# A change to a kernel

A Trainium2 kernel in raw Bass. Each change is traced through the code before it is run; then its result is given, and at the end why.

## The inputs

From the reference program:

~~~python
D_MODEL = 1024
BATCH = 1
SEQ = 256
DEPTH = 2
N_MIXERS = 2
N_MLA_LAYERS = (DEPTH + 1) // 2
N_DIL_LAYERS = DEPTH // 2
MLA_HEADS = 16
MLA_NOPE = 64
MLA_ROPE = 32
MLA_QK = MLA_NOPE + MLA_ROPE
MLA_V = 64
Q_LORA = 3 * D_MODEL // 8
KV_LORA = D_MODEL // 4
MLA_IN = Q_LORA + KV_LORA + MLA_ROPE
ROPE_THETA = 10000.0
Q_BLOCK = 128
DIL_GROUPS = ((128, 1), (512, 4), (2048, 16))
N_DIL_GROUPS = len(DIL_GROUPS)
DIL_HEADS = 16
DIL_HEAD_DIM = 64
DIL_IN = N_DIL_GROUPS * 3 * DIL_HEADS * DIL_HEAD_DIM
N_BUCKETS = 32
MAX_DISTANCE = 1024
D_FF = 4 * D_MODEL
N_MOD = 6
EPS = 1e-6
DEPTH_2 = 1
CHUNK = 64
MIX_WIDTH = D_MODEL
LRU_WIDTH = MIX_WIDTH // 2
LRU_BLOCKS = 8
LRU_BLOCK = LRU_WIDTH // LRU_BLOCKS
CONV_WIDTH = 4
LRU_C = 8.0
ATT_WIDTH = MIX_WIDTH - LRU_WIDTH
ATT_HEADS = 8
ATT_HEAD_DIM = ATT_WIDTH // ATT_HEADS
LEFT_CHUNKS = 8
BAND_CHUNKS = LEFT_CHUNKS + 1
REL_CLIP = 128
MEM_LEN = 256
MEM_HEADS = 4
MEM_HEAD_DIM = D_MODEL // MEM_HEADS
PEER_HEADS = 8
N_KEYS = 128
def setup_inputs(seed=0):
    out = dict(first_inputs(seed))
    for name, value in second_inputs(seed + 1).items():
        if name != "x":
            out[name + "_2"] = value
    return out
def setup_inputs(seed=0):
    import zlib
    import numpy as np
    out = dict(_drawn_inputs(seed))
    spreads = {}
    factors = {'norm_mix': 4.784,
     'mla_g_qa': 8.0,
     'mla_g_kva': 3.97,
     'mla_g_q': 8.0,
     'mla_g_k': 8.0,
     'dil_g_q': 8.0,
     'dil_g_k': 8.0,
     'rel_bias': 2.779,
     'conv_b_2': 2.688,
     'gate_a_b_2': 8.0,
     'gate_x_b_2': 8.0,
     'norm_grp_a_2': 3.547,
     'norm_grp_b_2': 3.643,
     'norm_cross_2': 8.0,
     'norm_mem_2': 8.0,
     'norm_ffn_2': 23.756,
     'norm_final_2': 7.937}
    for name, (base, spread) in spreads.items():
        noise = np.random.default_rng([zlib.crc32(name.encode()), seed]).standard_normal(out[name].shape)
        drawn = base * np.exp(spread * noise) if base else spread * noise
        out[name] = jnp.asarray(drawn.astype(out[name].dtype))
    for name, factor in factors.items():
        out[name] = (out[name] * factor).astype(out[name].dtype)
    return out
~~~

## The kernel

This version passes the check below. Parts that the changes do not touch are left out, as marked.

~~~python
from collections import deque
from contextlib import ExitStack
from itertools import chain
import numpy as np
import concourse.bass as bass
from concourse import mybir
ALU = mybir.AluOpType
ACT = mybir.ActivationFunctionType
F32 = mybir.dt.float32
I32 = mybir.dt.int32
U32 = mybir.dt.uint32
AX = mybir.AxisListType
# ... lines 13 to 41 left out
class Engine:
    def __init__(self, e):
        self.e, self.known = e, {}
    def wait_ge(self, sem, value):
        if value > self.known.get(id(sem), 0):
            self.known[id(sem)] = value
            self.e.wait_ge(sem, value)
# ... lines 49 to 52 left out
        return 0
class Sems:
# ... lines 55 to 60 stand in the diff
    def add(name, n, cols=1024, first=0):
        out.extend((name, first + i, cols) for i in range(n))
    add("mla_w_in", 4)
    add("mla_w_in", 2, 640, 4)
    add("mla_w_qb", 6, 768)
    add("mla_w_kvb", 4)
# ... lines 67 to 77 stand in the diff
    add("w_in_2v", 4)
    add("w_mem_k", 8)
# ... lines 80 to 85 left out
    add("ev", 128)
    return out
# ... lines 88 to 98 stand in the diff
    def sb(name, cols, dt=F32, where=ctx):
        count[0] += 1
        return where.enter_context(nc.sbuf_tensor(f"{name}_{count[0]}", [128, cols], dt))[:]
# ... lines 102 to 112 left out
    b.psum = ctx.enter_context(nc.psum_tensor("psum", [128, 8, 512], F32))
# ... lines 114 to 119 left out
    m.hh = pair("mla_h", 2048, s)
    m.ntmp = sb("ntmp", 768, where=s)
    with ExitStack() as early:
        m.first = sb("first", 16 * UNIT, where=early)
# ... lines 124 to 142 left out
    m.work = m.sqh
# ... lines 144 to 146 left out
    for layer in range(2):
        s = ExitStack()
        m = Bufs()
        m.hh = pair("mlp_h", 2048, s)
        m.sq = sb("mlp_sq", 2048, where=s)
# ... lines 152 to 156 left out
        b.mlp.append(m)
        s.close()
    m = b.dil = Bufs()
    s = ExitStack()
# ... lines 161 to 170 stand in the diff
        m.ot = sb("ot", 768, where=early)
# ... lines 172 to 178 stand in the diff
    m.memT = pair("memT", 2048, keep)
    m.memx = sb("memx", 2048, where=keep)
# ... lines 181 to 183 left out
    m.sq = sb("mix_sq", 2048, where=s)
    m.hh = pair("mix_h", 2048, s)
# ... lines 186 to 210 left out
    m.at = sb("at", 1024, where=s)
    m.work = sb("mix_work", 3072, where=s)
# ... lines 213 to 217 left out
    m.hh = pair("cross_h", 2048, s)
    m.sq = sb("cross_sq", 2048, where=s)
# ... lines 220 to 223 left out
    m.work = sb("cross_work", 3072, where=s)
# ... lines 225 to 227 left out
    lent.close()
    m = b.peer = Bufs()
# ... lines 230 to 236 stand in the diff
    m.qP = tail[2][:, 0:4096].rearrange("p (z t) -> p z t", z=16)
    m.sc = tail[6][:, 0:4096].rearrange("p (t z n) -> p t z n", t=2, z=16)
# ... lines 239 to 251 left out
        m.hh = pair("peer_h", 2048, t)
    with ExitStack() as t:
        m.one = [sb("one", 1024, where=t).rearrange("p (s t n) -> p s t n", s=2, t=4) for _ in range(4)]
# ... lines 255 to 264 left out
def vc(b, name, i, n=1):
    a, m = VEC[name]
    return b.vec[:, a + i:a + i + n]
def sp(pair, k, n=256, a=0, w=None):
    return [x[:, k * n + a:k * n + a + (n - a if w is None else w)] for x in pair]
# ... lines 270 to 273 left out
def tensor_program(e, b, S, at):
# ... lines 275 to 277 left out
    ident, ones, blk = cc(b, "ident"), cc(b, "ones"), cc(b, "blk")
    def take(*name):
        i, sem, key = free.popleft()
        if sem is not None:
            pe.wait_ge(sem, at[key])
        at[("bank",) + name] = i
        return b.psum[:, i, :]
    def give(*name, sem, key):
        free.append((at[("bank",) + name], sem, key))
    def mm(o, l, r, start, stop, mark=None, loose=False):
        i = e.matmul(o, l, r, start=start, stop=stop, skip_group_check=loose)
        if mark:
            i.then_inc(S.pe, 1)
            n[0] += 1
            at[mark] = n[0]
    def mm3(o, l, r, start, stop, unit=False, loose=False):
        e.matmul(o, l[0], r[0], start=start, stop=False, skip_group_check=loose)
        e.matmul(o, l[0], r[1], start=False, stop=False, skip_group_check=loose)
        i = e.matmul(o, l[1], r[0], start=False, stop=stop, skip_group_check=loose)
        if unit:
            i.then_inc(S.unit, 1)
    def tr(o, i, mark=None):
# ... lines 300 to 304 left out
    def weights(name, blk_):
        u = UNIT_OF[name, blk_]
        pe.wait_ge(S.lo, u + 1)
        return u % NSPLIT
    def wsp(j, a, m):
        return [b.wh[j][:, a:a + m], b.wl[j][:, a:a + m]]
# ... lines 311 to 315 left out
    def project(tag, name, m, src, src_at, out_sem, first=0, after=None):
        for c in range(m // 128):
# ... lines 318 to 326 left out
            if c % 2:
                give(tag, c // 2, sem=out_sem, key=(tag, "out", c // 2))
            if after:
                after(c)
    def tok_units(tag, name, first, src, src_at, width, out_sem):
        ps = take(tag)
# ... lines 333 to 341 left out
        give(tag, sem=out_sem, key=(tag, "out"))
# ... lines 343 to 356 left out
        ps = take(tag, "sum")
# ... lines 358 to 360 left out
        give(tag, "sum", sem=S.act, key=(tag, "ms"))
# ... lines 362 to 364 left out
        ps = b.psum[:, at["bank", tag, "total"], :]
# ... lines 366 to 376 left out
        project(tag, name, 1024, src, src_at, S.dve, after=after)
        square_sums(tag, 3, ring)
    def attention(tag, nh, scores, vals, dv, ptb, sbuf, out_sem, beside=None):
# ... lines 380 to 393 left out
        def s3(h):
            g = h % per
            if g == 0:
                take(tag, "o", h // per)
            ps = b.psum[:, at["bank", tag, "o", h // per], :]
            pe.wait_ge(S.act, at[tag, "probT", h])
            w = min(dv, 128)
            for x in range(dv // w):
                r, c = divmod(g * dv + x * w, 128)[::-1]
                for kb in range(2):
                    mm(ps[r:r + w, c * 256:c * 256 + 256], vals(h, kb)[:, x * w:(x + 1) * w],
                       ptb[:, h % 3, kb * 256:kb * 256 + 256], kb == 0, kb == 1,
                       mark=(tag, "pv", h) if kb == 1 and x == dv // w - 1 else None)
            if g == per - 1:
                give(tag, "o", h // per, sem=out_sem, key=(tag, "out", h // per))
# ... lines 409 to 415 left out
    def mla():
# ... lines 417 to 423 left out
        for s in range(6):
# ... lines 425 to 431 left out
            give("qb", s, sem=S.act, key=("qb", "out", s))
        for s in range(4):
            j = weights("mla_w_kvb", s)
            pe.wait_ge(S.dve, at["latT", "out", 4])
            for t in range(2):
# ... lines 437 to 445 left out
                give("kvb", s, t, sem=S.dve, key=("kvb", "v", s, t))
        def turned(key, x3, c0):
            ps = take(key + "T", c0)
            pe.wait_ge(S.pool, at["head", key, c0 // 8, "pool"])
            pe.wait_ge(S.dve, at["head", key, c0 // 8, "dve"])
# ... lines 451 to 454 left out
            give(key + "T", c0, sem=S.act if key == "q" else S.dve, key=(key + "T", "out", c0))
        q3, k3 = m.q_tok, m.k_tok.rearrange("p t h n -> p t (h n)")
        for key, x3 in (("q", q3), ("k", k3)):
# ... lines 458 to 470 left out
        work = m.work.rearrange("p (z b n) -> p z b n", z=2, b=3)
        attention("mla", 16, scores, lambda h, kb: m.v_tok[:, kb, h, :], 64, work[:, 1], work[:, 0], S.dve)
        residual("mla_o", "mla_w_o", m.hh, lambda k: (S.dve, ("mla", "out", k // 2)), m.sqh)
    def mlp(layer, norm):
# ... lines 475 to 477 left out
        acc = [take(tag, 2, i) for i in range(4)]
# ... lines 479 to 484 left out
        for c2 in range(4):
            give(tag, 2, c2, sem=S.dve, key=((tag, 2), "out", c2))
            square_sums((tag, 2), c2, m.rbf)
    def bias(t):
# ... lines 489 to 491 left out
        for gq in range(8):
            ps = take("bias", t, gq)
            for half in range(2):
# ... lines 495 to 507 left out
                at["bias", "half", t, gq, half] = n[0]
            give("bias", t, gq, sem=S.dve, key=("bias", "out", t, gq))
            if gq // 4 == t:
                for half in range(2):
                    give("bias", t, gq, half, sem=S.dve, key=("bias", "own out", t, gq, half))
            yield
        yield
    def dilated():
# ... lines 516 to 545 stand in the diff
            r0 = half * 64
            ps = take("ds", u)
            pe.wait_ge(S.dve, at["dqk", "out", c, 2])
            for g in range(3):
                q = m.qk[r0:r0 + 64, c % 2, 2 * g, tile]
                k = m.qk[r0:r0 + 64, c % 2, 2 * g + 1, slice(0, 256) if g == 0 else tile]
                o = ps[:, 0:256] if g == 0 else ps[:, 128 + g * 128:256 + g * 128]
                mm(o, q, k, True, True, mark=("dil", "scores", u) if g == 2 else None)
            give("ds", u, sem=S.dve, key=("dil", "biased", u))
        def s2(u):
            ps = take("dt", u)
            pe.wait_ge(S.dve, at["dil", "prob", u])
            for kb in range(4):
                tr(ps[:, kb * 128:kb * 128 + 128], wk[u % 3][:, kb * 128:kb * 128 + 128],
                   mark=("dil", "turned", u) if kb == 3 else None)
            give("dt", u, sem=S.act, key=("dil", "probT", u))
        def s3(u):
            c, t, half = u // 4, u // 2 % 2, u % 2
            if u % 4 == 0:
# ... lines 565 to 610 stand in the diff
                if c == 7:
                    e.matmul(o, w[1], x[:, 0, :], start=False, stop=last, skip_group_check=True).then_inc(S.unit, 1)
# ... lines 613 to 620 stand in the diff
    def mixer2():
# ... lines 622 to 630 left out
        side = memory()
        project(("in2", 0), "w_in_2", 512, m.hh, src_at, S.act, after=lambda c: next(side, None))
        for _ in side:
            pass
        def lru():
            yield
            for c in range(4):
# ... lines 638 to 645 left out
                give("gate", c, sem=S.act, key=("sigmoids", c))
        side = lru()
        project(("in2", 1), "w_in_2", 1536, m.hh, src_at, S.act, first=4, after=lambda c: next(side, None))
        for c2 in range(2):
# ... lines 650 to 658 left out
            give("v2", c2, sem=S.act, key=("v2", "out", c2))
# ... lines 660 to 667 left out
        work = m.work.rearrange("p (z b n) -> p z b n", z=2, b=3)
        attention("chunk", 8, scores, lambda h, kb: m.v2[:, kb, h * 64:h * 64 + 64], 64, work[:, 1], work[:, 0], S.act)
        for _ in side:
# ... lines 671 to 675 left out
    def cross():
        m, x = b.cross, b.mix
        phase("cross")
        for c2 in range(4):
# ... lines 680 to 690 left out
        work = m.work.rearrange("p (z b n) -> p z b n", z=2, b=3)
        attention("mem", 4, scores, lambda h, kb: m.vM[:, kb, h * 256:h * 256 + 256], 256, work[:, 1], work[:, 0], S.dve)
        residual("mo", "w_o_mem_2", x.memT, lambda k: (S.dve, ("mem", "out", k // 2)), m.ring)
    def peer():
# ... lines 695 to 698 left out
        for t in range(2):
            for z4 in range(4):
# ... lines 701 to 706 left out
                give("sc", t, z4, sem=S.act, key=("sc", "out", t, z4))
        project("eu", "eu", 16384, m.hh, src_at, S.act)
        for s, k in ((0, 2), (2, 1)):
# ... lines 710 to 715 left out
            give("sel", s, sem=S.dve, key=("selT", s))
# ... lines 717 to 725 left out
            give("one", q, sem=S.dve, key=("times", q))
        acc = [[take("acc", t, h) for h in range(2)] for t in range(2)]
        for t in range(2):
            for h in range(2):
                for c in range(4):
                    mm(acc[t][h][:, c * 128:c * 128 + 128], b.xs3[:, 4 * h + c, t * 128:t * 128 + 128], ident, c == 0,
                       False, loose=True)
# ... lines 733 to 746 left out
def scalar_program(e, b, S, at, d):
    ac = Engine(e)
    n = [0]
    nhi = [0]
    eps = cc(b, "eps")
    def act(o, i, f, mark=None, **kw):
        e.activation(o, i, f, **kw).then_inc(S.act, 1)
        n[0] += 1
        if mark:
            at[mark] = n[0]
        return n[0]
# ... lines 758 to 764 left out
    def unit(name, blk):
        u = UNIT_OF[name, blk]
        ahead(u)
        return u
    def bank(*name):
        return b.psum[:, at[("bank",) + name], :]
# ... lines 771 to 776 left out
        act(x, src, ACT.Identity, scale=scale, bias=eps, mark=(tag, "ms"))
        ac.wait_ge(S.act, n[0])
        act(y, x, ACT.Abs_reciprocal_sqrt, mark=(tag, "rs0"))
# ... lines 780 to 791 left out
    def square(tag, c2, ring, after):
# ... lines 793 to 799 left out
    def norm_x(tag, sums, shift, dst, sq, tmp):
        ac.wait_ge(S.pe, at[sums, "squares", 3])
        act(tmp[:, 256:512], bank(sums, "total")[:, 0:256], ACT.Identity, scale=1.0 / 1024, bias=eps,
            mark=(sums, "ms"))
        ac.wait_ge(S.act, n[0])
        act(tmp[:, 512:768], tmp[:, 256:512], ACT.Abs_reciprocal_sqrt, mark=(tag, "rs0"))
        for k in range(8):
            z = slice(k * 256, k * 256 + 256)
            ac.wait_ge(S.dve, at[tag, "scaled", k])
            if shift is None:
                act(dst[0][:, z], sq[:, z], ACT.Copy, mark=(tag, "hi", k))
            else:
                act(dst[0][:, z], sq[:, z], ACT.Identity, bias=shift(k), mark=(tag, "hi", k))
# ... lines 813 to 820 left out
    def attention(tag, nh, scale, biased, sbuf, ptb, st, per, out, before=None):
        for i in range(nh + 3):
            if i < nh:
# ... lines 824 to 827 left out
                for t in range(2):
                    act(sbuf[:, i % 3, t * 256:t * 256 + 256], src[:, t * 256:t * 256 + 256], ACT.Exp,
                        bias=st[:, 1, i, t:t + 1], scale=scale, accum_out=st[:, 2, i, t:t + 1],
# ... lines 831 to 837 left out
    def mla():
# ... lines 839 to 843 left out
        act(b.cond, b.cond, ACT.Silu, mark=("cond",))
# ... lines 845 to 879 left out
        act(m.trig, m.trig, ACT.Sin, mark=("trig",))
# ... lines 881 to 900 left out
        for x, key in enumerate("qk"):
            h = [m.hs[:, 128 * x + 32 * z:128 * x + 32 * z + 32] for z in range(4)]
            ac.wait_ge(S.dve, at["head", "sum", key])
            rsqrt(("head", key), h[0], 1.0 / 96, h[1], h[3])
        def turned(c0):
            ac.wait_ge(S.pe, at["qT", "turned", c0])
            act(m.qT[0:96, c0:c0 + 2, :], bank("qT", c0)[0:96].rearrange("p (c t) -> p c t", c=2), ACT.Copy,
                scale=vc(b, "g_q", 0)[0:96, :], mark=("qT", "out", c0))
# ... lines 909 to 913 left out
        work = m.work.rearrange("p (z b n) -> p z b n", z=2, b=3)
# ... lines 915 to 917 left out
    def mlp(layer, norm, sums):
        m, tag = b.mlp[layer], f"mlp{layer}"
        phase(tag)
        _, shift = shift_gain(b, layer, 3)
        norm_x(norm, sums, shift, m.hh, m.sq, m.tmp)
        for c in range(32):
            u = unit("mlp_w1", 32 * layer + c)
            if c % 2:
# ... lines 926 to 932 left out
                act(m.h1[0][:, c2 * 512:c2 * 512 + 512], r, ACT.Square, mark=((tag, 1), "hi", c2))
        for s in range(32):
            unit("mlp_w2", 32 * layer + s)
        for c2 in range(4):
            square((tag, 2), c2, m.rbf, ((tag, 2), "out", c2))
    def dilated():
# ... lines 939 to 965 stand in the diff
                ac.wait_ge(S.dve, at["dil", "negmax", i])
# ... lines 967 to 1003 stand in the diff
        m = b.mix
        phase("mix")
        norm_x("n4", ("mlp1", 2), None, m.hh, m.sq, m.tmp)
        def memory():
            ac.wait_ge(S.c_mem, 16)
            for t in range(2):
                ac.wait_ge(S.act, n[0])
                act(m.iaf, m.mt[:, t, :], ACT.Square, scale=1.0 / 32, accum_out=m.sm[:, t:t + 1])
# ... lines 1012 to 1022 left out
        def out(c2, u):
            kind, c = "xgqk"[c2 // 2], 2 * (c2 % 2)
# ... lines 1025 to 1034 left out
        side = memory()
# ... lines 1036 to 1040 left out
        for _ in side:
# ... lines 1042 to 1064 left out
        side = lru()
# ... lines 1066 to 1070 left out
        for c2 in range(2):
# ... lines 1072 to 1080 left out
        work = m.work.rearrange("p (z b n) -> p z b n", z=2, b=3)
        attention("chunk", 8, 1.0, True, work[:, 0], work[:, 1], m.st, 4, attended, lambda h: next(side, None))
        for _ in side:
# ... lines 1084 to 1099 left out
    def cross():
# ... lines 1101 to 1103 left out
        for c2 in range(4):
# ... lines 1105 to 1115 left out
        work = m.work.rearrange("p (z b n) -> p z b n", z=2, b=3)
# ... lines 1117 to 1119 left out
    def peer():
# ... lines 1121 to 1144 left out
        act(gd, gd, ACT.Exp, mark=("gate exp",))
        near = 0
        for q in range(64):
            o1 = m.one[q % 4][:, 0]
            for i in range(4):
                t = 4 * q + i
                if i == 1 or (i == 3 and q % 4):
# ... lines 1152 to 1159 left out
                    near_last[near] = act(o1[:, i, :], m.dist[near], ACT.Relu, scale=m.minus[1][:, t:t + 1],
                                          bias=m.selT[:, 2, t:t + 1], mark=("one", "act", q))
# ... lines 1162 to 1190 left out
def vector_program(e, b, S, at):
# ... lines 1192 to 1194 left out
    def op(i, mark=None):
# ... lines 1196 to 1200 left out
    def own():
        ve.wait_ge(S.dve, n[0])
    def tt(o, x, y, f, mark=None):
        return op(e.tensor_tensor(o, x, y, f), mark)
# ... lines 1205 to 1208 left out
    def stt(o, x, s, y, f0, f1, mark=None):
        return op(e.scalar_tensor_tensor(out=o, in0=x, scalar=s, in1=y, op0=f0, op1=f1), mark)
    def ttr(o, x, y, f0, f1, init, acc, mark=None):
        return op(e.tensor_tensor_reduce(out=o, in0=x, in1=y, scale=1.0, scalar=init, op0=f0, op1=f1, accum_out=acc),
                  mark)
    def cp(o, x, mark=None):
        return op(e.tensor_copy(o, x), mark)
    def red(o, x, f, mark=None):
        return op(e.tensor_reduce(o, x, AX.X, f), mark)
    def recip(o, x, mark=None):
# ... lines 1219 to 1226 left out
    def unit(name, blk):
        u = UNIT_OF[name, blk]
        ahead(u)
        return u
    def bank(*name):
        return b.psum[:, at[("bank",) + name], :]
# ... lines 1233 to 1239 left out
        for first, count in MOD_GROUPS:
# ... lines 1241 to 1256 left out
    def tick(every=1):
        ticks[0] += 1
        if ticks[0] % every == 0:
            next(mods, None)
# ... lines 1261 to 1274 left out
        s3, q3 = (x.rearrange("p (k t) -> p k t", k=nk) for x in (src, sq))
# ... lines 1276 to 1293 left out
    def norm_x(tag, gain, shift, dst, sq, tmp):
        def low(k):
            z = slice(k * 256, k * 256 + 256)
            if shift is None and k % 2:
                return
            ve.wait_ge(S.act, at[tag, "hi", k])
            if shift is None:
                tt(dst[1][:, z], sq[:, z], dst[0][:, z].bitcast(F32), ALU.subtract, mark=(tag, "lo", k))
            else:
                stt(dst[1][:, z], sq[:, z], shift(k), dst[0][:, z].bitcast(F32), ALU.add, ALU.subtract,
                    mark=(tag, "lo", k))
        rsqrt(tag, tmp[:, 256:512], tmp[:, 512:768], tmp[:, 0:256])
        own()
        for k in range(8):
            z = slice(k * 256, k * 256 + 256)
            stt(sq[:, z], b.xT[:, z], gain(k), tmp[:, 0:256], ALU.mult, ALU.mult, mark=(tag, "scaled", k))
            if k:
                low(k - 1)
        low(7)
    def modulated(layer, part, gain):
        first = 48 * layer + 8 * (part + 1)
# ... lines 1315 to 1336 left out
    def attention(tag, nh, scale, bias, sbuf, st, per, out, before=None, after=None):
# ... lines 1338 to 1366 left out
    def mla():
# ... lines 1368 to 1385 left out
        gain, shift = modulated(0, 0, vc(b, "norm_mix", 0, 8))
# ... lines 1387 to 1432 left out
        def rope(d1, d2, x1, x2, cs, sn, shape, sizes, w, mark=None):
# ... lines 1434 to 1462 left out
        for key in "qk":
            ve.wait_ge(S.act, at["head", "square", key])
            red(h4[key][0], squares[key].rearrange("p (h n) -> p h n", n=96), ALU.add, mark=("head", "sum", key))
        for key in "qk":
# ... lines 1467 to 1469 left out
        for key in "qk":
# ... lines 1471 to 1486 left out
        work = m.work.rearrange("p (z b n) -> p z b n", z=2, b=3)
# ... lines 1488 to 1492 left out
    def mlp(layer, norm, every, last):
        m, tag = b.mlp[layer], f"mlp{layer}"
        phase(tag)
        gain, shift = modulated(layer, 3, vc(b, "norm_mlp", 8 * layer, 8))
# ... lines 1497 to 1525 left out
    def bias(t):
        m = b.dil
        def compare(gq):
            for half in range(2):
# ... lines 1530 to 1532 left out
                if gq or t:
                    ve.wait_ge(S.pe, at["bias", "half", t if gq else 0, (gq - 1) % 8, half])
                stt(m.step[:, 4 * half:4 * half + 4, :], pq, cc(b, "lo"), pk, ALU.add, ALU.is_le,
                    mark=("compare", t, gq, half))
        def evac(gq):
# ... lines 1538 to 1540 left out
            ve.wait_ge(S.pe, at["bias", "all", t, gq, 1])
            tt(B[:, :, gq * 32:gq * 32 + 32], bank("bias", t, gq).rearrange("p (c h) -> p h c", h=16), mk, ALU.add,
               mark=("bias", "out", t, gq))
            if gq // 4 == t:
                for half in range(2):
                    ve.wait_ge(S.pe, at["bias", "own", t, gq, half])
# ... lines 1547 to 1560 left out
        evac(7)
        yield
# ... lines 1563 to 1572 stand in the diff
        own()
        tt(m.tabs[1], m.ot[:, 0:192], m.tabs[0].bitcast(F32), ALU.subtract, mark="tabs")
# ... lines 1575 to 1578 left out
        tt(pI[:, 0:320], pI[:, 0:320], pI[:, 320:321].broadcast_to([128, 320]), ALU.add)
# ... lines 1580 to 1606 stand in the diff
                c, t, h = i // 4, i // 2 % 2, 2 * (i // 4) + i % 2
                if i >= 3:
                    ve.wait_ge(S.pe, at["dil", "turned", i - 3])
                ve.wait_ge(S.pe, at["dil", "scores", i])
                ttr(wk[i % 3], bank("ds", i), m.B[:, t, h, :], ALU.add, ALU.max, -3e38, m.st[:, t, 0, h:h + 1],
                    mark=("dil", "biased", i))
                own()
                ts(m.st[:, t, 0, h:h + 1], m.st[:, t, 0, h:h + 1], -1.0, None, ALU.mult, mark=("dil", "negmax", i))
            if 0 <= i - 1 < 32:
                u = i - 1
                t, h = u // 2 % 2, 2 * (u // 4) + u % 2
                r = m.st[:, t, 1, h:h + 1]
                ve.wait_ge(S.act, at["dil", "exp", u])
                recip(r, r)
                own()
                ts(wk[u % 3], wk[u % 3], r, None, ALU.mult, mark=("dil", "prob", u))
            if 0 <= i - 3 and (i - 3) % 4 == 3:
                c = (i - 3) // 4
# ... lines 1625 to 1647 stand in the diff
            if c < 6:
                ve.wait_ge(S.pe, at["dil_o", "done", c // 2])
# ... lines 1650 to 1652 left out
            stt(xs, bank("dil_o", c // 2)[:, (c % 2) * 256:(c % 2) * 256 + 256], b.mod[:, 64 + c:65 + c], xs, ALU.mult,
                ALU.add, mark=("dil_o", "out", c // 2))
    def mixer2():
# ... lines 1656 to 1673 left out
        side = memory()
# ... lines 1675 to 1681 left out
        for _ in side:
# ... lines 1683 to 1739 left out
        side = lru()
# ... lines 1741 to 1746 left out
        work = m.work.rearrange("p (z b n) -> p z b n", z=2, b=3)
        attention("chunk", 8, 1.0, m.B2, work[:, 0], m.st, 4, None, lambda h: next(side, None))
        for _ in side:
            pass
        for tag, src, sq, gain, z in (("ya", m.Laf, m.xcf, "grp_a", 0), ("yb", m.at, m.raf, "grp_b", 1)):
# ... lines 1752 to 1756 left out
    def cross():
# ... lines 1758 to 1764 left out
        work = m.work.rearrange("p (z b n) -> p z b n", z=2, b=3)
# ... lines 1766 to 1809 left out
    def peer():
# ... lines 1811 to 1815 left out
        side = topk()
# ... lines 1817 to 1838 left out
        own()
# ... lines 1840 to 1849 stand in the diff
            if q >= 4:
                ve.wait_ge(S.pe, at["one", "mm", q - 4])
            tt(o2[:, 0:3], iota.unsqueeze(1).broadcast_to([128, 3, 128]),
               m.selT[:, 1, 4 * q:4 * q + 3].unsqueeze(2).broadcast_to([128, 3, 128]), ALU.is_equal)
            for i in (0, 3) if q % 4 == 0 else (0,):
                t = 4 * q + i
                ts(o1[:, i, :], iota, m.selT[:, 0, t:t + 1], m.selT[:, 2, t:t + 1], ALU.is_equal, ALU.mult,
                   mark=("one", "dve", q))
# ... lines 1858 to 1870 left out
        ve.wait_ge(S.act, at["final square",])
# ... lines 1872 to 1888 left out
def pool_program(e, b, S, at, d):
    po = Engine(e)
    n = [0]
    def tt(o, x, y, f, mark):
        e.tensor_tensor(o, x, y, f).then_inc(S.pool, 1)
        n[0] += 1
        at[mark] = n[0]
# ... lines 1896 to 1900 left out
    def modulation():
        i = 0
        for first, count in MOD_GROUPS:
            for c in range(count + 2):
                if c < count:
                    if i >= 2:
                        po.wait_ge(S.dve, at["ada", i - 2])
                    e.dma_start(b.araw[i % 2], d["ada_w"][first + c]).then_inc(S.ada[i % 2], 16)
# ... lines 1909 to 1915 left out
    def tick(count, every=1):
        for _ in range(count):
            ticks[0] += 1
            if ticks[0] % every == 0:
                next(mods, None)
# ... lines 1921 to 1928 left out
    def mla():
# ... lines 1930 to 1935 left out
        po.wait_ge(S.act, at["early", "sum", 12])
# ... lines 1937 to 1941 left out
        for x, key in enumerate("qk"):
            po.wait_ge(S.dve, at["head", "rs", key])
# ... lines 1944 to 1991 left out
    for _ in mods:
# ... lines 1993 to 1997 left out
def sync_program(e, b, S, at, d, out):
    sy = Engine(e)
    def weights(u):
        name, blk, cols = PLAN[u]
        if u >= NRAW:
            sy.wait_ge(S.lo, u - NRAW + 1)
        e.dma_start(b.raw[u % NRAW][:, 0:cols], d[name][blk][:, 0:cols]).then_inc(S.raw[u % NRAW], 16)
# ... lines 2005 to 2016 left out
def semaphores(nc, ctx):
    S = Sems()
    def sem(name):
        return ctx.enter_context(nc.semaphore("s_" + name))
    S.pe, S.act, S.dve, S.pool = sem("pe"), sem("act"), sem("dve"), sem("pool")
    S.hi, S.lo, S.unit = sem("hi"), sem("lo"), sem("unit")
    S.raw = [sem(f"raw{i}") for i in range(NRAW)]
    S.early = [sem(f"early{i}") for i in range(8)]
    S.ada = [sem(f"ada{i}") for i in range(2)]
    S.c_con, S.c_vec, S.c_x, S.c_cond, S.c_mem = sem("con"), sem("vec"), sem("x"), sem("cond"), sem("mem")
    S.pos_col, S.pos_rows, S.tables, S.mask = sem("pos_col"), sem("pos_rows"), sem("tables"), sem("mask")
    S.rb, S.gates, S.skT, S.norm_final, S.out = (sem("rb"), sem("gates"), sem("skT"), sem("norm_final"), sem("out"))
# ... lines 2029 to 2031 left out
    b, S, at = buffers(nc, ctx), semaphores(nc, ctx), Marks()
# ... lines 2033 to 2037 left out
    at.counting = False
# ... lines 2039 to 2059 left out
        at, n = CON[name]
# ... lines 2061 to 2071 left out
    put("lo", np.tile(low, 4)[:, None])
# ... lines 2073 to 2084 left out
    first = list(range(8)) + [15, 27, 50, 91, 166, 305, 559]
    first = list(range(9)) + [15, 27, 50, 91, 166, 305, 559]
# ... lines 2087 to 2136 left out
        at, n = VEC[name]
# ... lines 2138 to 2155 left out
    rows = np.zeros((128, 321), np.int32)
# ... lines 2157 to 2160 left out
    seq, _ = bucket_order()
# ... lines 2162 to 2197 left out
~~~

## The check

Each version is built for the chip and then run in the instruction-level simulator with its race detector on. The run must end, and the outputs must be finite and agree with the reference within bounds. A version can fail by a data race, a semaphore race, a deadlock, NaN or inf, wrong values, a read of memory that it has not written, or a refusal by the build. The simulator fills memory that was never written with NaN and refuses most reads of bytes that still belong to an earlier tile.

## Change 1, to the kernel above

~~~diff
--- before.py
+++ after.py
@@ -55,6 +55,43 @@
     pass
 class Bufs:
     pass
+def dil_order():
+    values = [("dil_v", 8 * g + x, x // 2) for g in range(3) for x in range(8)]
+    out = [e for e in values if e[2] < 3] + [("biased", 0, 0)]
+    summed = []
+    def after_unit():
+        if summed:
+            c, g = summed.pop(0)
+            out.append(("sum", c, g))
+            if g:
+                out.append(("mean", c, g))
+    for c in range(8):
+        steps = {4: 4 * c - 4, 5: 4 * c - 3, 0: 4 * c - 6, 1: 4 * c - 5}
+        for z in range(6):
+            out.append(("dil_qk", 8 * z + c, z))
+            after_unit()
+            if z == 3:
+                out.append(("mean", c, 0))
+            if z % 2:
+                out.append(("square", c, z // 2))
+                summed.append((c, z // 2))
+            if steps.get(z, -1) >= 0:
+                out.append(("step", steps[z], 0))
+            if c and z == 1:
+                out.append(("root", c - 1, 0))
+            if c and z == 2:
+                out += [("root square", c - 1, 0), ("scale", c - 1, 0), ("scale", c - 1, 1)]
+            if c and z == 3:
+                out.append(("scale", c - 1, 2))
+    late = [e for e in values if e[2] == 3]
+    out.append(late[0])
+    after_unit()
+    out += [late[1], ("step", 26, 0), ("root", 7, 0), late[2], ("root square", 7, 0), ("scale", 7, 0), late[3],
+            ("scale", 7, 1), ("scale", 7, 2), late[4], late[5]]
+    for e in ((27,), 0, (28,), 1, (29,), 2, (30,), 3, 4, (31,), 5, (32,), (33,), (34,), 6, 7):
+        out.append(("step", e[0], 0) if isinstance(e, tuple) else ("dil_w_o", e, 0))
+    return out
+DIL_ORDER = dil_order()
 PLAN = []
 def plan():
     out = []
@@ -67,11 +104,9 @@
     add("mla_w_o", 8)
     add("mlp_w1", 32)
     add("mlp_w2", 32)
-    add("dil_v", 24)
-    for c in range(8):
-        for z in range(6):
-            add("dil_qk", 1, first=8 * z + c)
-    add("dil_w_o", 8)
+    for kind, i, j in DIL_ORDER:
+        if kind in ("dil_v", "dil_qk", "dil_w_o"):
+            add(kind, 1, first=i)
     add("mlp_w1", 32, first=32)
     add("mlp_w2", 32, first=32)
     add("w_in_2", 16)
@@ -88,11 +123,6 @@
 PLAN = plan()
 UNIT_OF = {(name, blk): u for u, (name, blk, _) in enumerate(PLAN)}
 AHEAD = NSPLIT - 1
-def dil_steps(c, z):
-    i = {0: 4 * c - 5, 2: 4 * c - 4, 3: 4 * c - 3, 5: 4 * c - 2}.get(z, -1)
-    return [i] if i >= 0 else []
-DIL_TAIL = [("wo", 0), ("step", 27), ("wo", 1), ("wo", 2), ("step", 28), ("wo", 3), ("step", 29), ("wo", 4),
-            ("step", 30), ("wo", 5), ("step", 31), ("wo", 6), ("step", 32), ("step", 33), ("step", 34), ("wo", 7)]
 def buffers(nc, ctx):
     b = Bufs()
     count = [0]
@@ -161,10 +191,11 @@
     m.hh = pair("dil_h", 2048, s)
     m.qk = sb("qk", 2 * 6 * 256, where=s).rearrange("p (b z t) -> p b z t", b=2, z=6)
     with ExitStack() as values:
-        m.vt = sb("vt", 8 * 768, where=values).rearrange("p (c g t n) -> p c g t n", c=8, g=3, t=2)
+        m.vtf = sb("vt", 8 * 768, where=values)
+        m.vt = m.vtf.rearrange("p (c g t n) -> p c g t n", c=8, g=3, t=2)
     m.o = sb("dil_o", 8 * 768, F32R, s).rearrange("p (c x t) -> p c x t", c=8, x=3)
     m.B = sb("B", 2 * 16 * 512, where=s).rearrange("p (t h n) -> p t h n", t=2, h=16)
-    m.work = sb("work", 3072, where=s)
+    m.work = sb("work", 2048, where=s)
     m.st = sb("dst", 64, where=s).rearrange("p (t s h) -> p t s h", t=2, s=2)
     with ExitStack() as early:
         m.step = sb("step", 1024, F32R, early).rearrange("p (g q) -> p g q", g=8)
@@ -172,7 +203,8 @@
         m.maskc = sb("maskc", 1024, where=early)
         m.tabs = pair("tabs", 192, early)
         m.pF = sb("pF", 320, where=early)
-    m.hw = sb("head_work", 3072, where=s)
+    m.hw = sb("head_work", 6 * 512, where=s).rearrange("p (x g n) -> p x g n", x=2, g=3)
+    m.hsq = sb("head_squares", 4 * 512, where=s).rearrange("p (g n) -> p g n", g=4)
     s.close()
     keep = ExitStack()
     m = b.mix = Bufs()
@@ -230,7 +262,6 @@
     s = ExitStack()
     m.C = sb("C", 128 * 256, where=s)
     m.C3 = m.C.rearrange("p (i t) -> p i t", i=128)
-    m.Ct = m.C.rearrange("p (i t) -> p t i", i=128)
     tail = [m.C[:, (64 + 8 * z) * 256:] for z in range(8)]
     m.sq, m.skTf, m.tmp = tail[0][:, 0:2048], tail[1][:, 0:2048], tail[4][:, 0:768]
     m.skT = m.skTf.rearrange("p (z n) -> p z n", z=16)
@@ -516,30 +547,26 @@
         m = b.dil
         phase("dil")
         side = chain(bias(0), bias(1))
-        squared = []
-        wk = [m.work[:, i * 512:(i + 1) * 512] for i in range(6)]
-        for g in range(3):
-            for c2 in range(4):
-                ps = take("dv", g, c2)
-                for h in range(2):
-                    j = weights("dil_v", 8 * g + 2 * c2 + h)
-                    for t in range(2):
-                        for k in range(4):
-                            pe.wait_ge(S.dve, at["n2", "lo", 4 * h + k])
-                            mm3(ps[:, t * 256:t * 256 + 256], sp(m.hh, 4 * h + k, 256, t * 128, 128),
-                                wsp(j, k * 256, 256), h == 0 and t == 0 and k == 0, h == 1 and t == 1 and k == 3,
-                                unit=t == 1 and k == 3, loose=True)
-                    next(side, None)
+        wk = [m.work[:, i * 512:(i + 1) * 512] for i in range(4)]
+        def values(blk, c2):
+            g, h = blk // 8, blk % 2
+            if h == 0:
+                take("dv", g, c2)
+            ps = b.psum[:, at["bank", "dv", g, c2], :]
+            j = weights("dil_v", blk)
+            for t in range(2):
+                for k in range(4):
+                    pe.wait_ge(S.dve, at["n2", "lo", 4 * h + k])
+                    mm3(ps[:, t * 256:t * 256 + 256], sp(m.hh, 4 * h + k, 256, t * 128, 128),
+                        wsp(j, k * 256, 256), h == 0 and t == 0 and k == 0, h == 1 and t == 1 and k == 3,
+                        unit=t == 1 and k == 3, loose=True)
+            if h:
                 give("dv", g, c2, sem=S.act, key=("dv", "out", g, c2))
-        for _ in side:
-            pass
         def head_sums(c, g):
             ps = take("headsum", c, g)
-            w = 3 * ((3 * c + g) % 2)
             pe.wait_ge(S.act, at["head square", c, g])
-            mm(ps, blk, m.hw[:, w * 512:w * 512 + 512], True, True, mark=("headsum", c, g))
+            mm(ps, blk, m.hsq[:, (3 * c + g) % 4, :], True, True, mark=("headsum", c, g))
             give("headsum", c, g, sem=S.act, key=("headsum", "ms", c, g))
-            give("dqk", c, g, sem=S.dve, key=("dqk", "out", c, g))
         def s1(u):
             c, t, half = u // 4, u // 2 % 2, u % 2
             tile = slice(t * 128, t * 128 + 128)
@@ -565,46 +592,30 @@
                 take("do", c)
             ps = b.psum[:, at["bank", "do", c], :]
             pe.wait_ge(S.act, at["dil", "probT", u])
-            pe.wait_ge(S.act, at["dv", "out", 2, 3])
+            pe.wait_ge(S.act, at["dv", "out", 2, c // 2])
             r = half * 64
             for kb in range(4):
                 v = m.vt[:, c, 0, kb, r:r + 64] if kb < 2 else m.vt[:, c, kb - 1, t, r:r + 64]
-                mm(ps[r:r + 64, t * 128:t * 128 + 128], v, wk[3 + u % 3][:, kb * 128:kb * 128 + 128], kb == 0, kb == 3,
+                mm(ps[r:r + 64, t * 128:t * 128 + 128], v, wk[3][:, kb * 128:kb * 128 + 128], kb == 0, kb == 3,
                    mark=("dil", "pv", u) if kb == 3 else None)
             if u % 4 == 3:
                 give("do", c, sem=S.dve, key=("dil", "out", c))
         def step(i):
             if i < 32:
                 s1(i)
+            if 0 <= i - 3 < 32:
+                s3(i - 3)
             if 0 <= i - 2 < 32:
                 s2(i - 2)
-            if 0 <= i - 3 < 32:
-                s3(i - 3)
-        for c in range(8):
-            for z in range(6):
-                if z % 2 == 0:
-                    ps = take("dqk", c, z // 2)
-                j = weights("dil_qk", 8 * z + c)
-                for k in range(8):
-                    x = (z % 2) * 256
-                    mm3(ps[:, x:x + 256], wsp(j, k * 128, 128), sp(m.hh, k), k == 0, k == 7, unit=k == 7)
-                if squared:
-                    head_sums(*squared.pop(0))
-                if z % 2:
-                    squared.append((c, z // 2))
-                for i in dil_steps(c, z):
-                    step(i)
-        acc = []
-        for kind, i in DIL_TAIL:
-            if kind == "step":
-                step(i)
-                continue
-            if not acc:
-                acc = [take("dil_o", c2) for c2 in range(4)]
+        def rows(i):
+            if i == 0:
+                for c2 in range(4):
+                    take("dil_o", c2)
             j = weights("dil_w_o", i)
             pe.wait_ge(S.dve, at["dil", "out", i])
             for c in range(8):
-                o, w, x = acc[c // 2][:, (c % 2) * 256:(c % 2) * 256 + 256], wsp(j, c * 128, 128), m.o[:, i]
+                o = b.psum[:, at["bank", "dil_o", c // 2], (c % 2) * 256:(c % 2) * 256 + 256]
+                w, x = wsp(j, c * 128, 128), m.o[:, i]
                 first, last = i == 0 and c % 2 == 0, i == 7 and c % 2 == 1
                 mm(o, w[0], x[:, 0, :], first, False, loose=True)
                 mm(o, w[0], x[:, 1, :], False, False, loose=True)
@@ -613,8 +624,29 @@
                 else:
                     mm(o, w[1], x[:, 0, :], False, last, loose=True,
                        mark=("dil_o", "done", c // 2) if last else None)
-            if squared:
-                head_sums(*squared.pop(0))
+        for kind, i, z in DIL_ORDER:
+            if kind == "dil_v":
+                values(i, z)
+                next(side, None)
+            elif kind == "biased":
+                for _ in side:
+                    pass
+            elif kind == "dil_qk":
+                c = i % 8
+                if z % 2 == 0:
+                    take("dqk", c, z // 2)
+                ps = b.psum[:, at["bank", "dqk", c, z // 2], (z % 2) * 256:(z % 2) * 256 + 256]
+                j = weights("dil_qk", i)
+                for k in range(8):
+                    mm3(ps, wsp(j, k * 128, 128), sp(m.hh, k), k == 0, k == 7, unit=k == 7)
+            elif kind == "sum":
+                head_sums(i, z)
+            elif kind == "scale":
+                give("dqk", i, z, sem=S.dve, key=("dqk", "out", i, z))
+            elif kind == "step":
+                step(i)
+            elif kind == "dil_w_o":
+                rows(i)
         for c2 in range(4):
             give("dil_o", c2, sem=S.dve, key=("dil_o", "out", c2))
             square_sums("dil_o", c2, m.work)
@@ -939,27 +971,10 @@
         m = b.dil
         phase("dil")
         _, shift = shift_gain(b, 1, 0)
-        norm_x("n2", ("mlp0", 2), shift, m.hh, m.work[:, 0:2048], m.work[:, 2048:2816])
+        norm_x("n2", ("mlp0", 2), shift, m.hh, m.work[:, 0:2048], m.vtf[:, 0:768])
         ac.wait_ge(S.dve, at["tab diff"])
         act(m.tabs[0], m.ot[:, 0:192], ACT.Copy, mark=("tabs", "hi"))
-        for g in range(3):
-            for c2 in range(4):
-                for h in range(2):
-                    u = unit("dil_v", 8 * g + 2 * c2 + h)
-                ac.wait_ge(S.unit, u + 1)
-                act(m.vt[:, 2 * c2:2 * c2 + 2, g, :, :],
-                    bank("dv", g, c2).rearrange("p (t c n) -> p c t n", t=2, c=2), ACT.Copy, mark=("dv", "out", g, c2))
-        wk = [m.work[:, i * 512:(i + 1) * 512] for i in range(6)]
-        hw = [m.hw[:, i * 512:(i + 1) * 512] for i in range(6)]
-        later = []
-        def head_norm(c, g):
-            w = 3 * ((3 * c + g) % 2)
-            ac.wait_ge(S.pe, at["headsum", c, g])
-            act(hw[w + 1], bank("headsum", c, g), ACT.Identity, scale=1.0 / 64, bias=eps, mark=("headsum", "ms", c, g))
-            ac.wait_ge(S.act, n[0])
-            act(hw[w + 2], hw[w + 1], ACT.Abs_reciprocal_sqrt)
-            ac.wait_ge(S.act, n[0])
-            act(hw[w], hw[w + 2], ACT.Square, mark=("head rs0", c, g))
+        wk = [m.work[:, i * 512:(i + 1) * 512] for i in range(4)]
         def step(i):
             if i < 32:
                 c, t, h = i // 4, i // 2 % 2, 2 * (i // 4) + i % 2
@@ -967,37 +982,50 @@
                 act(wk[i % 3], wk[i % 3], ACT.Exp, bias=m.st[:, t, 0, h:h + 1], accum_out=m.st[:, t, 1, h:h + 1],
                     mark=("dil", "exp", i))
             if 0 <= i - 2 < 32:
+                if i >= 3:
+                    ac.wait_ge(S.pe, at["dil", "pv", i - 3])
                 ac.wait_ge(S.pe, at["dil", "turned", i - 2])
-                act(wk[3 + (i - 2) % 3], bank("dt", i - 2), ACT.Copy, mark=("dil", "probT", i - 2))
+                act(wk[3], bank("dt", i - 2), ACT.Copy, mark=("dil", "probT", i - 2))
             if 0 <= i - 3 and (i - 3) % 4 == 3:
                 c = (i - 3) // 4
                 ac.wait_ge(S.pe, at["dil", "pv", i - 3])
                 act(m.o[:, c, 0, :], bank("do", c)[:, 0:256], ACT.Copy, mark=("dil", "o hi", c))
-        for c in range(8):
-            for z in range(6):
-                u = unit("dil_qk", 8 * z + c)
-                if later:
-                    head_norm(*later.pop(0))
-                if z % 2:
-                    g = z // 2
+        for kind, i, z in DIL_ORDER:
+            if kind == "dil_v":
+                u = unit("dil_v", i)
+                if i % 2:
+                    g = i // 8
                     ac.wait_ge(S.unit, u + 1)
-                    past = 3 * c + g - 2
-                    if past >= 0:
-                        ac.wait_ge(S.dve, at["dqk", "out", past // 3, past % 3])
-                    else:
-                        ac.wait_ge(S.dve, at["bias", "out", 1, 7])
-                        ac.wait_ge(S.dve, at["bias", "own out", 1, 7, 1])
-                    act(hw[3 * ((3 * c + g) % 2)], bank("dqk", c, g), ACT.Square, mark=("head square", c, g))
-                    later.append((c, g))
-                for i in dil_steps(c, z):
-                    step(i)
-        for kind, i in DIL_TAIL:
-            if kind == "step":
+                    ac.wait_ge(S.dve, at["n2", "lo", 7])
+                    act(m.vt[:, 2 * z:2 * z + 2, g, :, :],
+                        bank("dv", g, z).rearrange("p (t c n) -> p c t n", t=2, c=2), ACT.Copy, mark=("dv", "out", g, z))
+            elif kind == "biased":
+                ac.wait_ge(S.dve, at["bias", "out", 1, 7])
+                ac.wait_ge(S.dve, at["bias", "own out", 1, 7, 1])
+            elif kind in ("dil_qk", "dil_w_o"):
+                u = unit(kind, i)
+            elif kind == "square":
+                ac.wait_ge(S.unit, u + 1)
+                past = 3 * i + z - 4
+                if past >= 0:
+                    ac.wait_ge(S.dve, at["dqk", "out", past // 3, past % 3])
+                act(m.hsq[:, (past + 4) % 4, :], bank("dqk", i, z), ACT.Square, mark=("head square", i, z))
+            elif kind == "mean":
+                if i:
+                    ac.wait_ge(S.dve, at["dqk", "out", i - 1, z])
+                ac.wait_ge(S.pe, at["headsum", i, z])
+                act(m.hw[:, 0, z, :], bank("headsum", i, z), ACT.Identity, scale=1.0 / 64, bias=eps,
+                    mark=("headsum", "ms", i, z))
+            elif kind == "root":
+                ac.wait_ge(S.act, n[0])
+                for g in range(3):
+                    act(m.hw[:, 1, g, :], m.hw[:, 0, g, :], ACT.Abs_reciprocal_sqrt, mark=("root", i, g))
+            elif kind == "root square":
+                for g in range(3):
+                    ac.wait_ge(S.act, at["root", i, g])
+                    act(m.hsq[:, (3 * i + g) % 4, :], m.hw[:, 1, g, :], ACT.Square, mark=("head rs0", i, g))
+            elif kind == "step":
                 step(i)
-                continue
-            unit("dil_w_o", i)
-            if later:
-                head_norm(*later.pop(0))
         for c2 in range(4):
             square("dil_o", c2, m.work, ("dil_o", "out", c2))
     def mixer2():
@@ -1563,10 +1591,10 @@
     def dilated():
         m = b.dil
         phase("dil")
-        wk = [m.work[:, i * 512:(i + 1) * 512] for i in range(6)]
+        wk = [m.work[:, i * 512:(i + 1) * 512] for i in range(4)]
         ts(vc(b, "dil_g_q", 0, 3), vc(b, "dil_g_q", 0, 3), 0.125, None, ALU.mult)
         gain, shift = modulated(1, 0, vc(b, "norm_mix", 8, 8))
-        norm_x("n2", gain, shift, m.hh, m.work[:, 0:2048], m.work[:, 2048:2816])
+        norm_x("n2", gain, shift, m.hh, m.work[:, 0:2048], m.vtf[:, 0:768])
         ve.wait_ge(S.tables, 16)
         tt(m.ot[:, 0:192], m.ot[:, 0:192], m.ot[:, 192:384], ALU.subtract, mark="tab diff")
         ve.wait_ge(S.act, at["tabs", "hi"])
@@ -1580,27 +1608,19 @@
         own()
         cp(m.pF, pI[:, 0:320])
         side = chain(bias(0), bias(1))
-        for c in range(24):
-            unit("dil_v", c)
-            tick(4)
-            next(side, None)
-        for _ in side:
-            pass
-        hw = [m.hw[:, i * 512:(i + 1) * 512] for i in range(6)]
-        later = []
         def head_norm(c, g):
-            w = 3 * ((3 * c + g) % 2)
+            sq, ms, y = m.hsq[:, (3 * c + g) % 4, :], m.hw[:, 0, g, :], m.hw[:, 1, g, :]
             ve.wait_ge(S.act, at["head rs0", c, g])
-            stt(hw[w], hw[w + 1], -0.5, hw[w], ALU.mult, ALU.mult)
-            own()
-            stt(hw[w], hw[w], 1.5, hw[w + 2], ALU.add, ALU.mult)
+            stt(sq, ms, -0.5, sq, ALU.mult, ALU.mult)
+            own()
+            stt(sq, sq, 1.5, y, ALU.add, ALU.mult)
             own()
             if c >= 2:
                 ve.wait_ge(S.pe, at["dil", "scores", 4 * (c - 2) + 3])
             ps = bank("dqk", c, g)
             for x, gain in enumerate(("dil_g_q", "dil_g_k")):
                 z = slice(256 * x, 256 * x + 256)
-                stt(m.qk[:, c % 2, 2 * g + x, :], ps[:, z], vc(b, gain, g), hw[w][:, z], ALU.mult, ALU.mult,
+                stt(m.qk[:, c % 2, 2 * g + x, :], ps[:, z], vc(b, gain, g), sq[:, z], ALU.mult, ALU.mult,
                     mark=("dqk", "out", c, g))
         def step(i):
             if i < 32:
@@ -1625,23 +1645,21 @@
                 ve.wait_ge(S.act, at["dil", "o hi", c])
                 tt(m.o[:, c, 1, :], bank("do", c)[:, 0:256], m.o[:, c, 0, :].bitcast(F32), ALU.subtract,
                    mark=("dil", "out", c))
-        for c in range(8):
-            for z in range(6):
-                unit("dil_qk", 8 * z + c)
-                if later:
-                    head_norm(*later.pop(0))
-                if z % 2:
-                    later.append((c, z // 2))
-                tick(2)
-                for i in dil_steps(c, z):
-                    step(i)
-        for kind, i in DIL_TAIL:
-            if kind == "step":
+        for kind, i, z in DIL_ORDER:
+            if kind in ("dil_v", "dil_qk", "dil_w_o"):
+                u = unit(kind, i)
+                if kind == "dil_v":
+                    next(side, None)
+                    tick(4)
+                elif kind == "dil_qk":
+                    tick(2)
+            elif kind == "biased":
+                for _ in side:
+                    pass
+            elif kind == "scale":
+                head_norm(i, z)
+            elif kind == "step":
                 step(i)
-                continue
-            u = unit("dil_w_o", i)
-            if later:
-                head_norm(*later.pop(0))
         mod_until(80)
         own()
         for c in range(8):
@@ -1840,10 +1858,10 @@
         for z in range(2):
             ts(m.minus[z], m.selT[:, 2 * z, :], -1.0, None, ALU.mult, mark="minus")
         def times(q):
-            v = m.Ct[:, 4 * q:4 * q + 4, :]
+            v = m.C3[:, :, 4 * q:4 * q + 4]
             ve.wait_ge(S.pe, at["one", "mm", q])
             ve.wait_ge(S.act, at["eu", "out", 63])
-            tt(v, bank("one", q).rearrange("p (t i) -> p t i", t=4), v, ALU.mult, mark=("times", q))
+            tt(v, bank("one", q).rearrange("p (t i) -> p i t", t=4), v, ALU.mult, mark=("times", q))
         iota = cc(b, "iota")
         for q in range(64):
             o1, o2 = m.one[q % 4][:, 0], m.one[q % 4][:, 1]
~~~

### Trace

1. Hunks in order.
- `dil_order()` builds one event list, `DIL_ORDER`, for PE, ACT and DVE.
- `plan()` takes the weight order from it.
- `dil_steps` and `DIL_TAIL` go.
- `m.vtf` names the flat `vt`; `m.work` shrinks from 3072 to 2048.
- `m.hw` becomes `[x=2, g=3, 512]`; `m.hsq` is new, 4×512.
- `m.Ct` goes.
- PE: `wk` has 4 slots; `values`; `head_sums` reads `hsq`.
- PE: `s3` waits on `dv out 2, c//2`, reads `wk[3]`, runs before `s2`; `rows`; the `dqk` give moves to "scale".
- ACT: norm scratch in `vtf`; mean per group, batched root, root square.
- DVE: the same scratch; `head_norm` on `hsq`/`hw`.
- Peer `times` iterates `p i t`.

2. The list by hand. First 18 value blocks (c2 0..2), then "biased". For c=1:
- z0: qk, sum(0,2), mean(0,2)
- z1: qk, square(1,0), root 0
- z2: qk, sum(1,0), root square 0, scale(0,0), scale(0,1)
- z3: qk, mean(1,0), square(1,1), scale(0,2)
- z4: qk, sum(1,1), mean(1,1), step 0
- z5: qk, square(1,2), step 1

For c=2 the steps are 2 (z0), 3 (z1), 4, 5; for c=7 they are 22..25. The tail gives 26..34, so each step appears once. Late blocks are 6, 7, 14, 15, 22, 23, and PLAN still holds 24+48+8 units.

3. Space. `work` loses 1024 columns and `hsq` adds 2048: net 4 KiB per partition. The total cannot be formed from the printed lines.

4. Do eight PSUM banks suffice? `take` pops `free`, so an empty deque would stop the build.
- c=7, z2: dqk(6,0..2), dqk(7,0), dqk(7,1), headsum(7,0) are six. `do` 5 was taken by `s3(20)` in step 23 and is given in step 26: seven. Headsum is given at once.
- z0 and z1: dqk(6,0..2), dqk(7,0), `do`, plus one transient: six.
- Tail: dqk(7,0..2), `dv`, `do` 5, one transient: six.
- After the scales: four `dil_o`, `do`, one transient: six.

The count never passes seven.

5. Can an early give deadlock? headsum(c,0) is given at z2 with key `("headsum","ms",c,0)`, marked by ACT at z3 after `unit(dil_qk)`. The takes at z2 are dqk(c,1) and headsum; z3 takes nothing; the next take is dqk(c,2) at z4, later in the list than the mean. ACT's `unit` at z3 prepares weights ahead, which needs earlier PE units and the weights' DMA; `ahead` is left out. `dqk` is given at "scale", where DVE marks it. `s3(u)` waits on probT(u), made in ACT step u+2; ACT step i waits on `pv i-3`, which PE issues in step i ahead of `s2(i-2)`. Step 26 runs `s3(23)`, c=5, needing `dv out 2,2` from the first part; `s3(24)` in step 27 needs `dv out 2,3`, made at late[5] just before. No wait points forward into a cycle.

6. `wk[3]`. Writer: `act(wk[3], bank("dt", i - 2), ...)` after `ac.wait_ge(S.pe, at["dil","pv",i-3])`, the last reader of the previous contents. At i=2 the bytes 1536:2048 last held norm `sq` chunks 6, 7, read by DVE `low`; ACT has waited on `n2 lo 7`, and `low(6)` precedes it on the same counter. Closed.

7. `vtf[:, 0:768]` as scratch. It is `vt[c=0]`, all g. `ac.wait_ge(S.dve, at["n2","lo",7])` precedes the first `vt` copy. The last DVE read, `stt` k=7, precedes `low(7)`. ACT's own `rs0` access is consumed by DVE `rsqrt` earlier in that chain. The previous owner of those bytes is in left-out lines.

8. `hsq` ring, slot (3c+g)%4. A slot has four uses: square (ACT), the `head_sums` read (PE), root square (ACT), DVE in place.
- square(1,0) takes slot 3 while group 0 holds 0..2.
- square(1,1), past=0, slot 0, waits on `dqk out 0,0`, the last reader from scale(0,0) at z2.
- square(1,2), past=1, waits on scale(0,1).
- square(2,0), past=2, waits on scale(0,2) from c=1, z3.
- square(7,2), past=19, is (6,1), scaled at z2.

Root square overwrites the slot PE read in `head_sums`; the mean of that group waited on `("headsum", i, z)` earlier in ACT's stream. The first writes follow "biased", whose two waits cover the `early` buffers that `hw`/`hsq` reuse; `hsq` may run past them into bytes released by earlier phases. Closed on the printed lines.

9. `hw[:, 0, g]`. mean(i,z) waits on `dqk out i-1, z`. mean(1,0) at z3 follows scale(0,0) at z2, which is why it was delayed. mean(1,1) at z4 follows scale(0,1); mean(1,2) at c=2, z0 follows scale(0,2). Root c-1 at z1 reads all three before mean(c,0) overwrites at z3; that wait passes through root square and DVE, so the ACT read is complete. `ac.wait_ge(S.act, n[0])` orders root after the means.

10. `hw[:, 1, g]`. Does root(i) overwrite `y` while scale(i-1,g) reads it? mean(i,0..2) all precede root(i) and each waited on `dqk out i-1, g`. ACT's earlier root-square reads are covered by `n[0]`. Closed by those waits.

11. PSUM bank `dqk`: PE writes, ACT squares, DVE scales. Square waits on `S.unit, u+1` with u the odd z unit. DVE waits on `head rs0`, later on `S.act` than the square. The next taker waits on `dqk out`. Both halves use `start` at k==0 in sequence; half 0 is complete when half 1 clears the bits, and its data stay.

12. `m.qk[c%2]`. head_norm(c) runs at iteration c+1 and waits on scores 4(c-2)+3=4c-5, issued at iteration c, z1. `s1(u)` waits on `dqk out c,2`: step 0 at c=1, z4 follows scale(0,2). Step 28 needs scale(7,2), placed before it. All six slices are written by then.

13. `rows(i)` waits on `dil out i`, made in step 4i+6: i=0..5 by step 26; rows 6 needs step 30 and rows 7 step 34, both earlier in the tail. In `mean`, bank reads by ACT follow the PE mark.

14. `square_sums("dil_o", c2, m.work)` uses a ring in 2048 columns. The ring slicing is left out. Four c2 of 512 would be 2048. `mla` passes `m.sqh` and `mlp` passes `m.rbf`, whose sizes are not printed either. ACT `square` waits on `dil_o out`, which follows rows 7 and therefore `pv 31` and `turned 31`.

15. "biased" drains the side generators after 18 calls on both PE and DVE; DVE's `step` reads `m.B` afterwards, behind waits that chain through ACT's "biased" waits.

16. `times`. `C3[:, :, 4q:4q+4]` is [128,128,4] indexed i,t; the bank viewed `p i t` gives element (t·128+i) at [i,t]. The pairing matches the former `Ct` form; one PSUM input, fp32. Remaining uses of `m.Ct` appear in no printed line.

17. Weighing. No printed line gives a race, cycle or wrong index. The open items are the 4 KiB growth, the `m.work` ring size, and `ahead`, all in left-out lines. The riskiest new access is the ACT square into the four-slot `hsq` ring, closed by `ac.wait_ge(S.dve, at["dqk","out", past // 3, past % 3])`. The forecast is a pass.

Verdict before the run: it passes the check (chance of passing: 66 in 100).

### Result

The version passed the check. It also gave the right result on a Trainium2 chip.

## Why change 1 passed

A near version deadlocked:

~~~text
DeadlockException: Deadlock detected!
simulate(): machine quiescent with 17 timeline(s) still parked — deadlock:
  core 0 I-12899: parked on SemWait { wait: SyncWait { sync_type: semaphore, id: 102, ant_name: Some("s_dve"), wait_mode: sem_ge_imm, wait_value: Some(442), wait_reg: None }, receive_overhead_ns: 12 }
  core 0 I-1890: parked on SemWait { wait: SyncWait { sync_type: semaphore, id: 102, ant_name: Some("s_dve"), wait_mode: sem_ge_imm, wait_value: Some(442), wait_reg: None }, receive_overhead_ns: 4 }
[cut]
~~~

From that version to this one:

~~~diff
--- before.py
+++ after.py
@@ -62,5 +62,8 @@
     def after_unit():
         if summed:
-            out.append(("sum",) + summed.pop(0))
+            c, g = summed.pop(0)
+            out.append(("sum", c, g))
+            if g:
+                out.append(("mean", c, g))
     for c in range(8):
         steps = {4: 4 * c - 4, 5: 4 * c - 3, 0: 4 * c - 6, 1: 4 * c - 5}
@@ -68,4 +71,6 @@
             out.append(("dil_qk", 8 * z + c, z))
             after_unit()
+            if z == 3:
+                out.append(("mean", c, 0))
             if z % 2:
                 out.append(("square", c, z // 2))
@@ -563,5 +568,4 @@
             mm(ps, blk, m.hsq[:, (3 * c + g) % 4, :], True, True, mark=("headsum", c, g))
             give("headsum", c, g, sem=S.act, key=("headsum", "ms", c, g))
-            give("dqk", c, g, sem=S.dve, key=("dqk", "out", c, g))
         def s1(u):
             c, t, half = u // 4, u // 2 % 2, u % 2
@@ -638,4 +642,6 @@
             elif kind == "sum":
                 head_sums(i, z)
+            elif kind == "scale":
+                give("dqk", i, z, sem=S.dve, key=("dqk", "out", i, z))
             elif kind == "step":
                 step(i)
@@ -1005,5 +1011,5 @@
                     ac.wait_ge(S.dve, at["dqk", "out", past // 3, past % 3])
                 act(m.hsq[:, (past + 4) % 4, :], bank("dqk", i, z), ACT.Square, mark=("head square", i, z))
-            elif kind == "sum":
+            elif kind == "mean":
                 if i:
                     ac.wait_ge(S.dve, at["dqk", "out", i - 1, z])
~~~

The tightest place is ScalarE's mean into `m.hw[:, 0, z, :]`, guarded by `ac.wait_ge(S.dve, at["dqk", "out", i - 1, z])`. DVE makes that mark in `head_norm`, which waits on `at["head rs0", c, g]`, an ACT instruction. The deciding rule comes from the code: a wait stops its engine's stream, so it must not depend on a later instruction of that stream.

In the near version ACT computed the mean at "sum". For c=1, `("sum", 1, 0)` comes at z=2, ahead of `("root square", 0, 0)` and `("scale", 0, 0)`. ACT waited for a DVE mark that needed its own later root square. The lines `if g:` and `if z == 3: out.append(("mean", c, 0))` move that mean behind the scale. Means (1,1) at z=4 and (1,2) at c=2, z=0 already follow scales (0,1) and (0,2).

The message shows I-12899 and I-1890 both parked on `s_dve` at 442. These are likely ACT's mean wait and PE's `take` of the `dqk` (0,0) bank, which `head_sums` gave early under the same key; the message names neither. The give now stands at "scale". Whether the early give deadlocks alone is not run.

The trace in hindsight. Step 3 overstated the growth: `hw` and `hsq` reuse the 3520 columns of the `early` buffers, as step 8 says, so the scope's peak goes from 3072 + 3520 to 2048 + 5120 columns, 576 more (2.25 KiB), not 4 KiB. Step 9 decided it: it saw that mean(1,0) at z3 follows scale(0,0) at z2, the ordering the near version lacked. Step 5 covered the `dqk` give at "scale". Step 17 named the `hsq` ring as the riskiest access, whereas the near run points at the mean's wait. Steps 3, 5, 7, 8 and 14 rested on left-out lines (space total, `ahead`, earlier owners of the bytes, the ring slicing), and step 4 did not count the `bias` banks. The pass settles the growth in space, the 2048-column `m.work` ring, `ahead` and any leftover use of `m.Ct`.

To carry over. When one event list drives several engines and a stage is deferred or batched, check each wait against its producer chain: no link may be an instruction that the waiting engine issues later in the list. Check the first group of an iteration separately, since its event can land just ahead of the deferred stage.
